# A change to a kernel

A Trainium2 kernel in raw Bass. Each change is traced through the code before it is run; then its result is given, and at the end why.

## The inputs

From the reference program:

~~~python
D_MODEL = 1024
BATCH = 1
SEQ = 256
DEPTH = 2
DEC_BATCH = 8
DEC_SEQ = 8
PAST_LEN = 2048
PAGE_SIZE = 128
HEAD_DIM = 128
DN_HEADS = 4
MOBA_HEADS = 4
DN_WIDTH = DN_HEADS * HEAD_DIM
MOBA_WIDTH = MOBA_HEADS * HEAD_DIM
MIX_WIDTH = DN_WIDTH + MOBA_WIDTH
DN_CONV = 4
DN_CHUNK = 64
MOBA_BLOCK = 256
MOBA_TOPK = 3
MOBA_QCHUNK = 32
SC_CONV = 3
FFN_CONV = 3
D_FF = 2816
N_ATT_LAYERS = (DEPTH + 1) // 2
N_CONV_LAYERS = DEPTH // 2
OFF_DN_QKV = 0
OFF_DN_Z = 3 * DN_WIDTH
OFF_DN_BETA = OFF_DN_Z + DN_WIDTH
OFF_DN_A = OFF_DN_BETA + DN_HEADS
OFF_MB_QKV = OFF_DN_A + DN_HEADS
IN_MIX_WIDTH = OFF_MB_QKV + 3 * MOBA_WIDTH
DEEPNORM_ALPHA = (2.0 * DEPTH) ** 0.25
DEEPNORM_BETA = (8.0 * DEPTH) ** -0.25
LN_EPS = 1e-5
NORM_EPS = 1e-6
NEG_INF = -1e30
kernel_name = "hybrid_gdn_moba_shortconv_step"
~~~

The reference program's inputs, by name, type and shape:

~~~text
x_prompt: float32 [1, 256, 1024]
x_sample: float32 [8, 8, 1024]
cache_k: float32 [1, 160, 128, 4, 128]
cache_v: float32 [1, 160, 128, 4, 128]
state_dn: float32 [1, 8, 4, 128, 128]
state_dn_conv: float32 [1, 8, 3, 1536]
state_sc_conv: float32 [1, 8, 2, 1024]
state_ffn_conv: float32 [2, 8, 2, 2816]
page_table: int32 [8, 16]
w_in_mix: float32 [1, 1024, 3592]
dn_conv_w: float32 [1, 4, 1536]
dn_a_log: float32 [1, 4]
dn_dt_bias: float32 [1, 4]
dn_norm_w: float32 [1, 128]
w_out_mix: float32 [1, 1024, 1024]
w_in_sc: float32 [1, 1024, 3072]
sc_conv_w: float32 [1, 3, 1024]
w_out_sc: float32 [1, 1024, 1024]
ln_mix_g: float32 [2, 1024]
ln_mix_b: float32 [2, 1024]
w_up: float32 [2, 1024, 5632]
ffn_conv_w: float32 [2, 3, 2816]
w_down: float32 [2, 2816, 1024]
ln_ffn_g: float32 [2, 1024]
ln_ffn_b: float32 [2, 1024]
~~~

## The kernel

This version passes the check below. Parts that the changes do not touch are left out, as marked.

~~~python
from contextlib import ExitStack
import concourse.bass as bass
from concourse import mybir
F32 = mybir.dt.float32
F32R = mybir.dt.float32r
I32 = mybir.dt.int32
ALU = mybir.AluOpType
ACT = mybir.ActivationFunctionType
AX = mybir.AxisListType
P = 128
D = 1024
KD = D // P
SEQ, NB, NT = 256, 8, 8
SMP = NB * NT
TOK = SEQ + SMP
H, HD = 4, 128
# ... lines 17 to 25 left out
SCALE = HD ** -0.5
# ... lines 27 to 29 left out
TILES = [(0, 128), (128, 128), (256, 64)]
# ... lines 31 to 37 left out
S_DOWN = [S_UP[0] + SLOT_FFN]
S_SC = S_DOWN[0] + SLOT_DOWN
S_SCO = S_SC + SLOT_SC
S_UP.append(S_SCO + SLOT_OUT)
S_DOWN.append(S_UP[1] + SLOT_FFN)
S_END = S_DOWN[1] + SLOT_DOWN
CREDIT = 4
PA_DN, PA_SC, PA_LMG, PA_LMB, PA_NW, PA_N = 0, 48, 72, 88, 104, 105
PB_F, PB_LFG, PB_LFB, PB_N = 0, 66, 82, 98
PC_N = 66
# ... lines 48 to 54 stand in the diff
""".split()
class Steps:
    def __init__(self, sem, names):
        self.sem, self.names, self.made = sem, names, []
        self.value = {n: i + 1 for i, n in enumerate(names)}
    def up(self, ins, name):
        self.made.append(name)
        assert self.names[len(self.made) - 1] == name, (name, len(self.made))
        ins.then_inc(self.sem, 1)
    def wait(self, eng, name):
# ... lines 65 to 115 left out
def trunk_program(nc, a, o):
    ctx = ExitStack()
    with ctx:
        def sb(name, shape, dt=F32, stack=ctx):
            return stack.enter_context(nc.sbuf_tensor(name, shape, dt))
        s = {n: ctx.enter_context(nc.semaphore(n)) for n in SEMS}
        bank = [ctx.enter_context(nc.psum_tensor(f"bank{i}", [P, 512], F32)) for i in range(8)]
# ... lines 123 to 150 left out
        keyb = sb("keyb", [P, 512], stack=sA)
# ... lines 152 to 183 left out
        eglS = sb("eglS", [P, 32], stack=s2)
        s2.close()
        s1.close()
        s3 = ExitStack()
        vring = sb("vring", [P, 4, 2, 512], stack=s3)
        sbias = sb("sbias", [P, 2, 576], stack=s3)
        pst = sb("pst", [P, 3, 8], stack=s3)
        bm = sb("bm", [P, 2], stack=s3)
        shift = sb("shift", [P, 3], stack=s3)
        dn = sb("dn", [P, 4], stack=s3)
# ... lines 194 to 199 stand in the diff
        prob = sb("prob", [P, 576], stack=s3)
# ... lines 201 to 208 stand in the diff
        orow = sb("orow", [SMP, 512], stack=s3)
        fold = sb("fold", [P, SMP], stack=s3)
        s31 = ExitStack()
        kvtok = sb("kvtok", [P, 2, 3, 512], stack=s31)
        s31.close()
        vxh = sb("vxh", [P, 2, 512], F32R, stack=s3)
        vxl = sb("vxl", [P, 2, 512], F32R, stack=s3)
        s3.close()
        sA.close()
        hh = sb("hh", [P, KF, TOK], F32R)
# ... lines 219 to 246 left out
        member = same8[:, 0:SMP:NT]
# ... lines 248 to 263 left out
        def vec(pack, row):
            return par[:, pack, row:row + 1]
# ... lines 266 to 270 left out
        pT = vr[:, 1536:3072]
        PROMPT = {0: "sums", 1: "kv0", 4: "scores", 6: "kv1", 11: "turn", 13: "values"}
        vh = hi[:, 1].rearrange("p k c -> p (k c)").rearrange("p (w j c) -> p w j c", w=2, c=512)
        vl = lo[:, 1].rearrange("p k c -> p (k c)").rearrange("p (w j c) -> p w j c", w=2, c=512)
        UNITS, VUNITS = 16, 8
        ALL, VALL = NB * UNITS, NB * VUNITS
        VALUES = {8: (1, 0), 10: (1, 1), 12: (1, 2), 14: (1, 3), 0: (2, 4), 2: (2, 5), 4: (2, 6), 5: (2, 7)}
        ROUND_V = {3: (1, 0), 5: (1, 1), 8: (1, 2), 10: (1, 3), 12: (1, 4), 14: (1, 5), 0: (2, 6), 2: (2, 7)}
        LAST_V = VALL - VUNITS
        vhs = [vh[:, 0], vh[:, 1], vxh[:, :, :]]
        vls = [vl[:, 0], vl[:, 1], vxl[:, :, :]]
# ... lines 282 to 287 stand in the diff
            if not isinstance(value, int) or value > 0:
                eng.wait_ge(s[sem], value)
        last2 = acc[:, :]
        mbh = mb[:, :].rearrange("p (c w) -> p c w", w=TOK)
        CONV = [48, 48 + 3 * KF + 3 * KD]
        REL = [32, 32 + KF + KD]
        TAIL_BANK = (4, 7, 6)
        REL_SC, CONV_SC = 32 + KF, 48 + 3 * KF
        def hraw_y(t):
            return cb[0:TILES[t][1], D * t:D * t + D]
        block = ctx.enter_context(nc.Block())
        @block.sync
        def _(sp_):
# ... lines 301 to 326 left out
            for n in range(4 * NB + 5):
# ... lines 328 to 332 left out
                if n < 4 * NB:
                    after(sp_, "kT_mm", 4 * n - 4)
# ... lines 335 to 339 left out
                for m in (2 * n - 10, 2 * n - 9):
                    if m >= 0:
                        after(sp_, "v_lo", m - 3)
# ... lines 343 to 374 left out
        def _(pool):
            made = [0]
            def link(ins):
                PO.up(ins, f"const{made[0]}")
                PO.wait(pool, f"const{made[0]}")
                made[0] += 1
            def select(x, pattern, base, cm, fill, op=ALU.is_ge):
                link(pool.affine_select(out=x, in_=x, compare_op=op, fill=fill, base=base, pattern=pattern,
                                        channel_multiplier=cm))
            link(pool.memset(ident[:], 0.0))
# ... lines 385 to 395 left out
            for src, pack, row, n in PAR:
                pool.dma_start(prows[row:row + n, pack, :], src).then_inc(s["params_in"], 16)
            pool.dma_start(dnrows[0:24, :], a["state_dn_conv"][0].rearrange("b k c -> (b k) c")).then_inc(s["hist_in"], 16)
            with nc.allow_non_contiguous_dma(reason="eight gate columns of a wide row"):
# ... lines 400 to 403 left out
            link(pool.memset(onesD[:], 1.0 / D))
            link(pool.memset(eps6[:], NORM_EPS))
            cin3 = cin[:, :].rearrange("p (c w) -> p c w", w=WD)
            PO.up(pool.memset(cin3[:, :, 0:3], 0.0), "cin_zero")
            link(pool.memset(upper[:], 1.0))
            select(upper[:], [[1, P]], 0, -1, 0.0)
            link(pool.memset(lower[:], 1.0))
            select(lower[:], [[-1, P]], -1, 1, 0.0)
            link(pool.memset(bs[:, 7, :], 1.0))
            link(pool.tensor_copy(bs[:, 0, :], ident[:]))
            for l in range(1, 7):
                z, n = 1 << l, P >> l
                link(pool.memset(bs[:, l, :], 1.0))
# ... lines 417 to 419 left out
            link(pool.tensor_sub(bdiff[:, :, :], bs[:, 1:8, :], bs[:, 0:7, :]))
            link(pool.tensor_copy(same8[:], bs[0:SMP, 3, 0:SMP]))
            link(pool.tensor_mul(upper8[:], upper[0:SMP, 0:SMP], same8[:]))
            link(pool.tensor_mul(lower8[:], lower[0:SMP, 0:SMP], same8[:]))
            link(pool.memset(ltri[:], 1.0))
            select(ltri[:], [[1, NBLK], [-1, NBLK]], -1, 0, 0.0)
            link(pool.iota(iot[:, 128:384], pattern=[[1, 256]], base=-128, channel_multiplier=-1))
            link(pool.iota(iot[:, 0:128], pattern=[[1, 128]], base=0, channel_multiplier=0))
            link(pool.iota(iot[:, 384:401], pattern=[[-PAGE, NPG + 1]], base=PAST, channel_multiplier=1))
            link(pool.tensor_copy(iof[:, 0:401], iot[:, 0:401]))
            for h in range(H):
                link(pool.tensor_scalar(promptb[:, h, :], iof[:, 128:384], SLOPES[h], None, ALU.mult))
            select(promptb[:, :, :], [[0, H], [-1, 256]], 128, 1, NEG)
            link(pool.tensor_copy(c128[:], iof[:, 0:128]))
            link(pool.memset(slope[:], SLOPES[H - 1]))
            link(pool.memset(back[:], NT * (H - 1.0)))
            for h in range(H - 1, 0, -1):
                select(slope[:], [[0, 1]], -NT * h, 1, SLOPES[h - 1])
                select(back[:], [[0, NPG + 1]], -NT * h, 1, NT * (h - 1.0))
            link(pool.tensor_sub(back[:], iof[0:32, 384:401], back[:]))
            link(pool.tensor_scalar(ownb[:], c128[0:32, 0:120], 56.0, None, ALU.subtract))
            link(pool.tensor_sub(ownb[:], ownb[:], back[:, NPG:NPG + 1].to_broadcast([32, 120])))
            link(pool.tensor_scalar(iof[0:32, 0:120], ownb[:], 0.0, NEG, ALU.is_gt, ALU.mult))
            link(pool.tensor_mul(ownb[:], ownb[:], slope[:, 0:1].to_broadcast([32, 120])))
            link(pool.tensor_add(ownb[:], ownb[:], iof[0:32, 0:120]))
# ... lines 445 to 448 left out
            PO.up(pool.tensor_copy(iof[:, 0:324].rearrange("p (c b s) -> p c b s", c=12, s=3),
                                   cin3[:, :, SEQ:SEQ + 99].rearrange("p c (b s) -> p c b s", s=11)[:, :, :, 0:3]), "dnlast")
# ... lines 451 to 469 left out
            PE.wait(pool, "ksT")
            for h in range(H):
                x = s0[:, NB * h:NB * h + NB, :]
                PO.up(pool.tensor_tensor(x, x, last(eglS[:, NB * h:NB * h + NB], HD), ALU.mult), f"s0g{h}")
            DV.wait(pool, "state1")
            pool.dma_start(o["dn_p"][0, 0].rearrange("h d v -> d h v"), t4(spr[:, :])).then_inc(s["stores"], 16)
            for h in range(H):
                DV.wait(pool, f"stS{h}")
                pool.dma_start(o["dn_s"][0, :, h].rearrange("b d v -> d b v"), s0[:, NB * h:NB * h + NB, :])\
                    .then_inc(s["stores"], 16)
# ... lines 480 to 490 stand in the diff
                queries_lo(b)
            for kv, (op, os_) in enumerate((("k_p", "k_s"), ("v_p", "v_s"))):
                AC.wait(pool, f"kvtok{3 * kv + 2}")
                pool.dma_start(o[op][0, 0].rearrange("(t p) h d -> p t (h d)", p=P), kvtok[:, kv, 0:2, :]).then_inc(s["stores"], 16)
                pool.dma_start(o[os_][0].rearrange("b t h d -> (b t) (h d)"), kvtok[0:SMP, kv, 2, :]).then_inc(s["stores"], 16)
            for n in range(LAST_V):
                pool.wait_ge(s["v_hi"], n + 1)
                pool.tensor_tensor(vls[n % 3], vring[:, n % 4], vhs[n % 3], ALU.subtract).then_inc(s["v_lo"], 1)
                b = n // VUNITS + 2
                if b < NB and n % VUNITS == 2:
# ... lines 501 to 503 left out
            def accumulate(n):
                for m in range(1, KD - 2):
# ... lines 506 to 508 left out
                    PO.up(pool.tensor_tensor(lnt[:, 0, :], xres[:, 0, :] if m == 1 else lnt[:, 0, :], xres[:, m, :],
                                             ALU.add), f"accs{n}_{m}")
# ... lines 511 to 515 left out
                    PO.up(pool.tensor_tensor(lnt[:, 1, :], lnt[:, 1, :], sq[:, m % 2, :], ALU.add), f"accq{n}_{m}")
            def normed_lo(n):
                for m in range(KD):
                    AC.wait(pool, f"lnh{n}_{m}")
                    PO.up(pool.tensor_tensor(xl[:, m, :], xres[:, m, :], xh[:, m, :], ALU.subtract), f"x{n}_{m}")
# ... lines 521 to 524 left out
            def tails(name, n, op, os_):
# ... lines 526 to 529 left out
                PO.up(pool.tensor_copy(last2[:, 0:18 * n].rearrange("p (c b s) -> p c b s", c=n, s=2),
                                       cb3[:, 0:n, SEQ:SEQ + 90].rearrange("p c (b s) -> p c b s", s=10)[:, :, :, 0:2]),
# ... lines 532 to 566 left out
        def _(act):
            def copy(out, in_):
                return act.activation(out, in_, ACT.Copy)
            def split_hi(n, p):
                act.wait_ge(s["raw_in"], 32 * n + 32)
                act.wait_ge(s["chunk_done"], 4 * n + (2 * p - 2 + CREDIT))
                copy(hi[:, p], weight(n)[:, :, 256 * p:256 * p + 256]).then_inc(s["hi_done"], 1)
# ... lines 574 to 577 left out
            for k in range(KD):
                DV.wait(act, f"xres{k}")
                AC.up(copy(xh[:, k, :], xres[:, k, :]), f"xh{k}")
            split_hi(0, 0)
            for i, n in enumerate((PA_N, PB_N, PC_N)):
                PE.wait(act, "parT")
                AC.up(copy(par[:, i, 0:n], bank[4][:, 128 * i:128 * i + n]), f"par{i}")
# ... lines 585 to 587 left out
            AC.up(copy(cin3[:, :, 259:347].rearrange("p c (b s) -> p c b s", s=11)[:, :, :, 0:3],
# ... lines 589 to 599 left out
            with act.Fori(0, 3) as i:
                def to_rows(j):
                    copy(cin[:, bass.ds((4 * i + j) * WD + 3, SEQ)], bank[j][:, 0:SEQ])
                    copy(cin[:, bass.ds((4 * i + j) * WD + 259, 88)].rearrange("p (b s) -> p b s", s=11)[:, :, 3:11],
                         bank[j][:, SEQ:TOK].rearrange("p (b t) -> p b t", t=NT)).then_inc(s["rel_act"], 1)
# ... lines 605 to 614 left out
            def to_heads(i):
                return lambda j: copy(mbh[:, 4 * i + j, :], bank[j][:, 0:TOK]).then_inc(s["rel_act"], 1)
            def l2_logs(cs):
                for c in cs:
                    PE.wait(act, f"ss{c}")
                    AC.up(act.activation(l2n[:, c, :], bank[4 + c % 4][:, 0:LD], ACT.Ln, bias=eps6[:, 0:1]), f"ssln{c}")
# ... lines 621 to 624 left out
            for g in range(3):
                PE.wait(act, f"dntail{g}")
                AC.up(copy(dnrows[32:59, 512 * g:512 * g + 512], bank[4 + g][0:27, :]), f"dntail{g}")
# ... lines 628 to 671 left out
            for u in range(2):
                ins = copy(kq[:, 256 * u:256 * u + 256].rearrange("p (a t) -> p a t", t=NT),
                           bank[5][:, :].rearrange("p (a u t) -> p a u t", u=2, t=NT)[:, :, u, :])
            AC.up(ins, "ksTsb")
            for n, (l, t) in enumerate(INV):
# ... lines 677 to 680 left out
                AC.up(copy(wsb[t][0:sz, 0:H * sz], bank[(0, 3, 6)[t]][0:sz, 0:H * sz]), f"wsb{n}")
            PE.wait(act, "vn0")
            AC.up(copy(vnew[:, :], bank[0][:, :]), "vnsb0")
            PE.wait(act, "vn2")
            AC.up(copy(vnewS, bank[7][0:SMP, :]), "vnsb2")
            PE.wait(act, "o0")
            AC.up(copy(oT[:, :, 0:128], t4(bank[1][:, :])), "oT0")
            PE.wait(act, "st0")
            PE.wait(act, "vn1")
            AC.up(copy(vnew[:, :], bank[0][:, :]), "vnsb1")
            PE.wait(act, "o1")
            AC.up(copy(oT[:, :, 128:256], t4(bank[1][:, :])), "oT1")
# ... lines 693 to 696 left out
            def o_logs(hs):
                for h in hs:
                    PE.wait(act, f"oss{h}")
                    AC.up(act.activation(qg[:, h, :], bank[6 + h % 2][:, 0:TOK], ACT.Ln, scale=1.0 / HD, bias=eps6[:, 0:1]),
                          f"oln{h}")
            def kv_rows(cs):
                for i in cs:
                    n = TILES[i % 3][1]
                    PE.wait(act, f"kvT{i}")
                    AC.up(copy(kvtok[0:n, i // 3, i % 3, :], bank[5 + i % 3][0:n, :]), f"kvtok{i}")
            def prompt(u):
# ... lines 708 to 712 left out
                if u == 3:
                    DV.wait(act, "mixo")
                    AC.up(copy(xh[:, 0:4, :], oT), "mixh_done")
# ... lines 716 to 719 left out
                if u in (8, 9):
                    for h in range(H):
# ... lines 722 to 724 left out
                        AC.up(act.activation(x, x, ACT.Exp, bias=pst[:, 0, i:i + 1], accum_out=pst[:, 1, i:i + 1]),
                              f"pexp{i}")
                if u == 12:
                    for g in range(3):
                        PE.wait(act, f"pT{g}")
                        AC.up(copy(pT[:, 512 * g:512 * g + 512], bank[5 + g][:, :]), f"pTsb{g}")
                if u == 15:
                    for t in range(2):
                        PE.wait(act, f"po{t}")
                        AC.up(copy(xh[:, 4:8, 128 * t:128 * t + 128], t4(bank[5 + t][:, :])), f"poh{t}")
                    AC.wait(act, "kvtok5")
                    AC.up(copy(voh[:, :], kvtok[0:SMP, 1, 2, :]), "voh")
            def kT_hi(n):
                act.wait_ge(s["kT_mm"], n + 1)
                after(act, "s_mm", n - 2)
# ... lines 740 to 746 stand in the diff
                if n == 2:
                    act.wait_ge(s["stores"], 16 * 11)
                copy(vhs[n % 3], vring[:, n % 4]).then_inc(s["v_hi"], 1)
            def exponentials(c):
                act.wait_ge(s["shifted"], c + 1)
                after(act, "pT_mm", c)
                act.activation(prob[0:32, 512:576], sbias[0:32, c % 2, 512:576], ACT.Exp, bias=shift[0:32, 2:3],
                               accum_out=dn[0:32, 2:3])
                for i in range(2):
                    x = slice(BLK * i, BLK * i + BLK)
                    ins = act.activation(prob[:, x], sbias[:, c % 2, x], ACT.Exp, bias=shift[:, i:i + 1],
                                         accum_out=dn[:, i:i + 1])
                ins.then_inc(s["p_exp"], 1)
            def turned(c):
                act.wait_ge(s["pT_mm"], c + 1)
                after(act, "v_mm", VUNITS * c)
                copy(pTs[:, 0:NPG, 0, :], bank[6][:, :].rearrange("p (j r) -> p j r", r=32))
                copy(pTs[0:SMP, NPG, 0, :], pTown_b).then_inc(s["pT_hi"], 1)
            def out_rows(d):
                act.wait_ge(s["v_mm"], VUNITS * d + VUNITS)
                act.wait_ge(s["recip"], d + 1)
                after(act, "o_mm", d)
                act.activation(orow[:, :], bank[5][0:SMP, :], ACT.Identity, scale=rinv[:, 2 * (d % 2) + 1:2 * (d % 2) + 2])\
                   .then_inc(s["o_row"], 1)
            def out_hi(d):
                act.wait_ge(s["o_mm"], d + 1)
                copy(xh[:, 4:8, SEQ + NT * d:SEQ + NT * d + NT], bank[6][:, 0:32].rearrange("p (h t) -> p h t", h=H))\
# ... lines 774 to 777 left out
            kT_hi(0)
            kT_hi(1)
            for b in range(NB + 2):
                for u in range(UNITS):
                    if b * UNITS + u + 2 < ALL:
                        kT_hi(b * UNITS + u + 2)
# ... lines 784 to 804 left out
            def norm(n, gpack, grow, bpack, brow):
# ... lines 806 to 812 left out
                for m in range(KD):
                    DV.wait(act, f"t2_{n}_{m}")
                    AC.up(act.activation(xres[:, m, :], hraw[:, m % 2, :], ACT.Identity, scale=vec(gpack, grow + m),
                                         bias=vec(bpack, brow + m)), f"ln{n}_{m}")
                    if n < 3:
                        AC.wait(act, f"ln{n}_{m}")
                        AC.up(copy(xh[:, m, :], xres[:, m, :]), f"lnh{n}_{m}")
            cb3 = cb[:, :].rearrange("p (c w) -> p c w", w=WF)
            def history(name, n):
                PE.wait(act, f"{name}_hist")
                PO.wait(act, f"{name}_zero")
                AC.up(copy(cb3[:, 0:n, 258:338].rearrange("p c (b s) -> p c b s", s=10)[:, :, :, 0:2],
                           bank[6][:, 0:16 * n].rearrange("p (c b k) -> p c b k", c=n, b=NB)), f"{name}_hist")
            def tails(name, n, groups):
                for g in groups:
                    w = min(512, P * n - 512 * g)
                    PE.wait(act, f"{name}_tail{g}")
                    AC.up(copy(rows[0:18, 512 * g:512 * g + w], bank[TAIL_BANK[g % 3]][0:18, 0:w]), f"{name}_tail{g}")
            def feed_forward(layer):
                base = S_UP[layer]
                act.preload_act_table(ACT.Gelu)
                with act.Fori(0, SLOT_FFN) as i:
                    for j in (0, 1):
                        chunk(i + base, j)
                        copy(cb[:, bass.ds((2 * i + j) * WF + 2, SEQ)], bank[j][:, 0:SEQ])
                        copy(cb[:, bass.ds((2 * i + j) * WF + 258, 80)].rearrange("p (b s) -> p b s", s=10)[:, :, 2:10],
                             bank[j][:, SEQ:TOK].rearrange("p (b t) -> p b t", t=NT)).then_inc(s["rel_act"], 1)
# ... lines 840 to 844 left out
                    for j in (0, 1):
                        act.wait_ge(s["h_done"], 2 * i + (KF * layer + j + 3))
                        copy(hh[:, bass.ds(2 * i + j, 1), :], hraw[:, j:j + 1, :]).then_inc(s["hh_done"], 1)
# ... lines 848 to 880 left out
            with act.Fori(0, 4) as i:
                n = i + S_SC
                for j in (0, 1):
                    chunk(n, j)
                    act.wait_ge(s["sc_prod"], 2 * i + (j + 1))
                    copy(hraw[:, j, :], bank[j][:, 0:TOK]).then_inc(s["rel_act"], 1)
                split_hi(i + (S_SC + 1), 0)
                split_hi(i + (S_SC + 1), 1)
            for n in range(S_SC + 4, S_SC + 6):
                split_hi(n + 1, 0)
                for j in range(4):
                    DV.wait(act, f"scp{4 * (n - S_SC - 4) + j}")
                    AC.up(copy(hh[:, 4 * (n - S_SC - 4) + j, :], hraw[:, j % 2, :]), f"sch{4 * (n - S_SC - 4) + j}")
# ... lines 894 to 901 left out
            for i in range(6):
                n = TILES[i // 2][1]
                PE.wait(act, f"yT{i}")
                AC.up(copy(hraw_y(i // 2)[:, 512 * (i % 2):512 * (i % 2) + 512], bank[i][0:n, :]), f"y{i}")
        @block.vector
        def _(dve):
            def split_lo(n, p):
                dve.wait_ge(s["hi_done"], 2 * n + (p + 1))
                dve.tensor_tensor(lo[:, p], weight(n)[:, :, 256 * p:256 * p + 256], hi[:, p], ALU.subtract)\
# ... lines 911 to 913 left out
            def tt(out, a_, b_, op):
                return dve.tensor_tensor(out, a_, b_, op)
# ... lines 916 to 922 left out
            DV.up(dve.scalar_tensor_tensor(out=pair[:, :], in0=two[:, :, 1], scalar=float(POOL), in1=two[:, :, 0],
                                           op0=ALU.mult, op1=ALU.add), "pages")
# ... lines 925 to 927 left out
            for k in range(KD):
                AC.wait(dve, f"xh{k}")
                DV.up(tt(xl[:, k, :], xres[:, k, :], xh[:, k, :], ALU.subtract), f"xl{k}")
# ... lines 931 to 934 left out
            with dve.Fori(0, 3) as i:
                for q in range(2):
# ... lines 937 to 939 left out
                    for r in range(4):
                        for jj in range(2):
# ... lines 942 to 951 left out
                            else:
                                ins = dve.scalar_tensor_tensor(out=y, in0=x, scalar=w, in1=y, op0=ALU.mult, op1=ALU.add)
# ... lines 954 to 957 left out
            for i, at in ((B_, 0), (X_, 4)):
                dve.tensor_copy(gates[:, i, 0:8].rearrange("p (t h) -> p t h", h=H),
                                bank[7][:, 0:16].rearrange("p (t h) -> p t h", h=8)[:, :, at:at + 4])
                ins = dve.tensor_copy(gates[0:SMP, i, 8:12], bank[7][0:SMP, 16 + at:20 + at])
# ... lines 962 to 965 left out
            DV.up(tt(g3[X_], g3[X_], dt3, ALU.add), "gxa")
# ... lines 967 to 972 left out
            dve.tensor_scalar(gates[:, L1, :], gates[:, L1, :], 1.0, None, ALU.add)
            DV.up(dve.tensor_scalar(gates[:, EB, :], gates[:, EB, :], 1.0, None, ALU.add), "gone")
# ... lines 975 to 979 left out
            DV.up(dve.scalar_tensor_tensor(out=gates[:, X_, :], in0=gates[:, X_, :], scalar=0.0, in1=gates[:, L1, :],
                                           op0=ALU.max, op1=ALU.add), "gsp")
# ... lines 982 to 993 left out
            for c in range(8):
                AC.wait(dve, f"rn{c // 4}")
                x = qkv[:, c * WF:c * WF + LD]
                ins = dve.scalar_tensor_tensor(out=x, in0=x, scalar=SCALE if c < 4 else 1.0, in1=l2n[:, c, :],
# ... lines 998 to 1000 left out
            DV.up(dve.tensor_copy(smp.rearrange("p c (b s) -> p c b s", s=NT),
                                  qk3[:, :, 259:347].rearrange("p c (b s) -> p c b s", s=11)[:, :, :, 0:NT]), "qkn")
            for t, (_, n) in enumerate(TILES):
# ... lines 1004 to 1010 left out
                tt(t4(dsc[0][0:n, 0:H * n]), t4(gcb[0:n, 0:H * n]), last(gate(GC, t, n), n), ALU.subtract)
                DV.up(tt(gate(KD_, t, n), gate(GL, t, n), gate(GC, t, n), ALU.subtract), f"cumsb{t}")
# ... lines 1013 to 1038 left out
                else:
                    kq5 = kq.rearrange("p (h b u t) -> p h b u t", h=H, b=NB, u=2)
                    for h in range(H):
                        dve.tensor_copy(kq5[:, h, :, 0, :], head(4 + h, 2).rearrange("p (b t) -> p b t", t=NT))
                        ins = tt(kq5[:, h, :, 1, :], head(h, 2).rearrange("p (b t) -> p b t", t=NT), vnew[:, 64 * h:64 * h + 64].rearrange("p (b t) -> p b t", t=NT),
                                 ALU.mult)
                    DV.up(ins, "qg2")
            for n, (l, t) in enumerate(INV):
                sz = TILES[t][1]
                w, u, v = ((0, 1, 2), (3, 4, 5), (6, 7, 7))[t]
                if l == 0:
                    PE.wait(dve, f"invw{n}")
                    PO.wait(dve, f"lm{n}")
                    tt(t4(TT[t]), mid(ident[0:sz, 0:sz], H), t4(bank[w][0:sz, 0:H * sz]), ALU.subtract)
                    DV.up(tt(t4(T_[t]), mid(ident[0:sz, 0:sz], H), t4(lmb[n % 2][0:sz, 0:H * sz]), ALU.subtract), f"inv{n}")
                else:
                    PE.wait(dve, f"invu{n}")
                    off = 256 if t == 2 else 0
                    tt(T_[t], T_[t], bank[u][0:sz, 0:H * sz], ALU.subtract)
                    DV.up(tt(TT[t], TT[t], bank[v][0:sz, off:off + H * sz], ALU.subtract), f"inv{n}")
                if (l, t) == (0, 2):
# ... lines 1060 to 1062 left out
                    DV.up(tt(rhsS, rhsS, vtok[0:SMP, 2, :], ALU.add), "rhs2")
# ... lines 1064 to 1068 left out
                    for i in range(4):
                        dve.tensor_scalar(keyb[:, PAGE * i:PAGE * i + PAGE], c128[:, :], spread[:, i:i + 1], spread[:, 4:5],
                                          ALU.subtract, ALU.mult)
# ... lines 1072 to 1077 left out
            def add_state(h):
# ... lines 1079 to 1082 left out
                tt(y[:, 0:512], y[:, 0:512], bank[bk][:, :], ALU.add)
                DV.up(tt(y[:, 512:1024], y[:, 512:1024], bank[bk + 1][:, :], ALU.add), f"stS{h}")
# ... lines 1085 to 1090 left out
            DV.up(tt(rtmp[:, :], rtmp[:, :], vtok[:, 1, :], ALU.add), "rhs1")
            apart(1)
            PE.wait(dve, "o2")
            qs = kq[:, 256:512].rearrange("p (h b t) -> p h b t", h=H, t=NT)
            DV.up(tt(oT[:, :, SEQ:TOK].rearrange("p h (b t) -> p h b t", t=NT),
                     bank[5][:, 0:256].rearrange("p (h b t) -> p h b t", h=H, t=NT), qs, ALU.add), "oT2")
# ... lines 1097 to 1101 left out
            DV.up(tt(spr[:, :], spr[:, :], bank[2][:, :], ALU.add), "state1")
# ... lines 1103 to 1106 left out
            def prompt(u):
# ... lines 1108 to 1114 left out
                if u == 4:
                    AC.wait(dve, "mixh_done")
                    DV.up(tt(xl[:, 0:4, :], oT, xh[:, 0:4, :], ALU.subtract), "mixl_done")
                if u == 5:
                    PE.wait(dve, "ps0")
                    DV.up(dve.scalar_tensor_tensor(out=pl0, in0=t4(bank[5][:, :]), scalar=SCALE, in1=promptb[:, :, 128:256],
                                                   op0=ALU.mult, op1=ALU.add), "plog0")
                if u == 6:
                    PE.wait(dve, "ps1")
                    for q in range(2):
                        ins = dve.scalar_tensor_tensor(out=pl1[:, 2 * q:2 * q + 2, :],
                                                       in0=bank[6 + q][:, :].rearrange("p (h c) -> p h c", h=2), scalar=SCALE,
                                                       in1=promptb[:, 2 * q:2 * q + 2, :], op0=ALU.mult, op1=ALU.add)
                    DV.up(ins, "plog1")
                if u in (5, 6):
                    t, x = u - 5, (pl0, pl1)[u - 5]
                    DV.wait(dve, f"plog{t}")
                    DV.up(dve.tensor_reduce(pst[:, 2, 4 * t:4 * t + 4], x, AX.X, ALU.max), f"pmaxa{t}")
# ... lines 1133 to 1135 left out
                if u in (10, 11):
                    t, x = u - 10, (pl0, pl1)[u - 10]
                    AC.wait(dve, f"pexp{4 * t + 3}")
                    DV.up(dve.reciprocal(pst[:, 2, 4 * t:4 * t + 4], pst[:, 1, 4 * t:4 * t + 4]), f"prec{t}")
                    DV.wait(dve, f"prec{t}")
                    DV.up(tt(x, x, last(pst[:, 2, 4 * t:4 * t + 4], 128 + 128 * t), ALU.mult), f"pnorm{t}")
                if u == 15:
                    for t in range(2):
                        AC.wait(dve, f"poh{t}")
                        DV.up(tt(xl[:, 4:8, 128 * t:128 * t + 128], t4(bank[5 + t][:, :]),
# ... lines 1146 to 1151 stand in the diff
                tt(fold[:, 32 * i:32 * i + 32], ident[:, 0:32], ident[:, 32:64], ALU.add)
            DV.up(tt(prob[:, 0:32], ident[:, 64:96], ident[:, 96:128], ALU.add), "foldb")
            DV.wait(dve, "foldb")
            for i in range(2):
                ins = tt(fold[:, 32 * i:32 * i + 32], fold[:, 32 * i:32 * i + 32], prob[:, 0:32], ALU.add)
            DV.up(ins, "rowc")
            DV.wait(dve, "rowc")
            rows_made = [0]
            def link(ins):
                rows_made[0] += 1
                ins.then_inc(s["row"], 1)
                dve.wait_ge(s["row"], rows_made[0])
# ... lines 1164 to 1189 stand in the diff
                ties = tie_b.rearrange("p (n m) -> p n m", m=NBLK)
                gm, gn = mid(gm_b, NBLK), last(gsum[:, :], NBLK)
                tt(wins, gm, gn, ALU.is_gt)
                link(tt(ties, gm, gn, ALU.is_equal))
                link(tt(ties, ties, ltri[:, :, :], ALU.mult))
                link(tt(wins, ties, wins, ALU.add))
                link(dve.tensor_reduce(rank_b, wins, AX.X, ALU.add))
            def shifts(c):
                link(dve.tensor_scalar(pen_b, rank_b, TOPK - 0.5, NEG, ALU.is_gt, ALU.mult))
                for g in range(4):
                    ins = tt(bmax[:, 2 * g:2 * g + 2], pen_b[:, 2 * g:2 * g + 2], bm[32 * g:32 * g + 32, :], ALU.add)
                link(ins)
                link(dve.tensor_reduce(r1[:, 0:1], bmax[:, :], AX.X, ALU.max))
                after(dve, "p_exp", c)
                for g in range(4):
                    tt(shift[32 * g:32 * g + 32, 0:2], pen_b[:, 2 * g:2 * g + 2], r1[:, 0:1].to_broadcast([32, 2]), ALU.subtract)
                dve.tensor_scalar(shift[0:32, 2:3], r1[:, 0:1], -1.0, None, ALU.mult).then_inc(s["shifted"], 1)
            def turned(c):
                dve.wait_ge(s["pT_hi"], c + 1)
                tt(pTs[:, 0:NPG, 1, :], bank[6][:, :].rearrange("p (j r) -> p j r", r=32), pTs[:, 0:NPG, 0, :], ALU.subtract)
                tt(pTs[0:SMP, NPG, 1, :], pTown_b, pTs[0:SMP, NPG, 0, :], ALU.subtract).then_inc(s["pT_lo"], 1)
            def reciprocals(c):
                x = 2 * (c % 2)
                dve.wait_ge(s["pT_mm"], c + 1)
                link(dve.tensor_reduce(rinv[:, x:x + 1], den_b, AX.X, ALU.add))
                dve.reciprocal(rinv[:, x + 1:x + 2], rinv[:, x:x + 1]).then_inc(s["recip"], 1)
            def out_lo(d):
                dve.wait_ge(s["o_hi"], d + 1)
                x = slice(SEQ + NT * d, SEQ + NT * d + NT)
                tt(xl[:, 4:8, x], bank[6][:, 0:32].rearrange("p (h t) -> p h t", h=H), xh[:, 4:8, x], ALU.subtract)\
                    .then_inc(s["o_lo"], 1)
            def v_lo(n):
                dve.wait_ge(s["v_hi"], n + 1)
                tt(vls[n % 3], vring[:, n % 4], vhs[n % 3], ALU.subtract).then_inc(s["v_lo"], 1)
            kT_lo(0)
            kT_lo(1)
            for b in range(NB + 2):
                for u in range(UNITS):
                    if b * UNITS + u + 2 < ALL:
                        kT_lo(b * UNITS + u + 2)
                    if b == 0:
# ... lines 1231 to 1238 stand in the diff
                            ranks(b - 1)
                        if u == 3:
                            shifts(b - 1)
                        if u == 7:
                            turned(b - 1)
# ... lines 1244 to 1254 stand in the diff
                        out_lo(b - 2)
                    if (b, u) == (NB - 1, 11):
                        split_lo(S_OUT, 0)
                    if u in ROUND_V:
                        n = (b - ROUND_V[u][0]) * VUNITS + ROUND_V[u][1]
                        if LAST_V <= n < VALL:
                            if n == LAST_V:
                                dve.wait_ge(s["v_lo"], LAST_V)
                            v_lo(n)
            split_lo(S_OUT, 1)
            def residual(n, m, slot):
                chunk(slot, m % 4)
                DV.up(dve.scalar_tensor_tensor(out=xres[:, m, :], in0=xres[:, m, :], scalar=ALPHA, in1=bank[m % 4][:, 0:TOK],
                                               op0=ALU.mult, op1=ALU.add), f"r{n}_{m}")
            def norm(n, following):
# ... lines 1270 to 1273 left out
                DV.up(tt(lnt[:, 3, :], bank[5][:, 0:TOK], lnt[:, 2, :], ALU.subtract), f"vara{n}")
                DV.wait(dve, f"vara{n}")
                DV.up(dve.tensor_scalar(lnt[:, 3, :], lnt[:, 3, :], 0.0, LN_EPS, ALU.max, ALU.add), f"var{n}")
                for m in range(KD):
                    ins = tt(xres[:, m, :], xres[:, m, :], lnt[:, 4, :], ALU.subtract)
# ... lines 1279 to 1310 left out
            def convolve(c, w0, nch, y, i, jj, r, base):
# ... lines 1312 to 1317 left out
                else:
                    ins = dve.scalar_tensor_tensor(out=y, in0=x, scalar=w, in1=y, op0=ALU.mult, op1=ALU.add)
                ins.then_inc(s["conv_step"], 1)
            def padded(x):
                return x.rearrange("p (b s) -> p b s", s=10)[:, :, 0:NT]
            def feed_forward(layer):
                base = S_UP[layer]
                w0 = P + PB_F if layer == 0 else 2 * P
                with dve.Fori(0, SLOT_FFN) as i:
# ... lines 1327 to 1332 left out
                    for j in (0, 1):
                        dve.wait_ge(s["gelu_done"], 2 * i + (KF * layer + j + 1))
                        chunk(i + base, 2 + j)
                        tt(hraw[:, j, 0:SEQ], acc[:, WF * j:WF * j + SEQ], bank[2 + j][:, 0:SEQ], ALU.mult)
                        tt(hraw[:, j, SEQ:TOK].rearrange("p (b t) -> p b t", t=NT), padded(acc[:, WF * j + 258:WF * j + 338]),
                           bank[2 + j][:, SEQ:TOK].rearrange("p (b t) -> p b t", t=NT), ALU.mult).then_inc(s["h_done"], 1)
                    for j in (0, 1):
                        dve.wait_ge(s["hh_done"], 2 * i + (KF * layer + j + 1))
                        tt(hl[:, bass.ds(2 * i + j, 1), :], hraw[:, j:j + 1, :], hh[:, bass.ds(2 * i + j, 1), :], ALU.subtract)\
# ... lines 1342 to 1350 left out
            with dve.Fori(0, 4) as i:
                split_lo(i + (S_SC + 1), 0)
                for j in (0, 1):
                    dve.wait_ge(s["rel_act"], 2 * i + (REL_SC + j + 1))
                    chunk(i + S_SC, 2 + j)
                    tt(cb[:, bass.ds((2 * i + j) * WF + 2, SEQ)], hraw[:, j, 0:SEQ], bank[2 + j][:, 0:SEQ], ALU.mult)
                    tt(cb[:, bass.ds((2 * i + j) * WF + 258, 80)].rearrange("p (b s) -> p b s", s=10)[:, :, 2:10],
                       hraw[:, j, SEQ:TOK].rearrange("p (b t) -> p b t", t=NT),
                       bank[2 + j][:, SEQ:TOK].rearrange("p (b t) -> p b t", t=NT), ALU.mult).then_inc(s["sc_prod"], 1)
# ... lines 1360 to 1366 left out
            for i in range(2):
                n = S_SC + 4 + i
                for j in range(4):
# ... lines 1370 to 1376 left out
                    tt(hraw[:, m % 2, 0:SEQ], y[:, 0:SEQ], bank[j][:, 0:SEQ], ALU.mult)
                    DV.up(tt(hraw[:, m % 2, SEQ:TOK].rearrange("p (b t) -> p b t", t=NT), padded(y[:, 258:338]),
                             bank[j][:, SEQ:TOK].rearrange("p (b t) -> p b t", t=NT), ALU.mult), f"scp{m}")
                    AC.wait(dve, f"sch{m}")
                    DV.up(tt(hl[:, m, :], hraw[:, m % 2, :], hh[:, m, :], ALU.subtract), f"schl{m}")
# ... lines 1382 to 1390 left out
        def _(pe):
            def mm(out, lhsT, rhs, start=True, stop=True, **kw):
                return pe.matmul(out, lhsT, rhs, start=start, stop=stop, **kw)
# ... lines 1394 to 1396 left out
            for k in range(KD):
                if k >= 4:
                    DV.wait(pe, f"xres{k - 4}")
                for t, (at, n) in enumerate(TILES):
                    ins = pe.transpose(bank[k % 4][:, at:at + n], xtok[0:n, t, P * k:P * k + P], ident[0:n, 0:n])
# ... lines 1402 to 1437 left out
            for t, (at, n) in enumerate(TILES):
                for k in range(KD):
                    ins = mm(bank[7][0:n, 8 * t:8 * t + 8], xres[:, k, at:at + n], wba[:, k, :], k == 0, k == KD - 1)
# ... lines 1441 to 1508 left out
            for l in range(7):
# ... lines 1510 to 1534 left out
                if l:
                    for n, t in todo:
# ... lines 1537 to 1539 left out
                        for h in range(H):
                            q = slice(sz * h, sz * h + sz)
# ... lines 1542 to 1544 left out
            def new_values(t, rhs):
                for h in range(H):
                    q = slice(P * h, P * h + P)
                    ins = mm(bank[0][:, q], TT[t][:, q], rhs[:, q])
                PE.up(ins, f"vn{t}")
            def outputs(t):
                AC.wait(pe, f"vnsb{t}")
                for h in range(H):
                    q = slice(P * h, P * h + P)
# ... lines 1554 to 1557 left out
                for h in range(H):
                    q = slice(P * h, P * h + P)
# ... lines 1560 to 1582 left out
            for h in range(H):
                q = slice(P * h, P * h + P)
# ... lines 1585 to 1602 left out
            def kv_rows(cs):
                for i in cs:
                    at, n = TILES[i % 3]
                    for h in range(H):
                        ins = pe.transpose(bank[5 + i % 3][0:n, P * h:P * h + P], mbh[:, 4 + 4 * (i // 3) + h, at:at + n],
                                           ident[:, :])
                    PE.up(ins, f"kvT{i}")
            def prompt(stage):
                if stage == "sums":
# ... lines 1612 to 1615 left out
                if stage == "scores":
                    AC.wait(pe, "kvtok2")
                    for h in range(H):
                        ins = mm(bank[5][:, P * h:P * h + P], mbh[:, h, 0:P], mbh[:, 4 + h, 0:P])
                    PE.up(ins, "ps0")
                    for h in range(H):
                        ins = mm(bank[6 + h // 2][:, 256 * (h % 2):256 * (h % 2) + 256], mbh[:, h, P:2 * P],
                                 mbh[:, 4 + h, 0:2 * P])
# ... lines 1624 to 1645 left out
            def transpose(n):
                g, h = divmod(n, H)
                x = (g + 1) % 2
                if h == 0:
                    pe.wait_ge(s[f"k_in{x}"], 64 * (g // 2 + 1))
                after(pe, "kT_lo", n - 2)
                for j in range(4):
                    ins = pe.transpose(bank[n % 3][:, P * j:P * j + P], kring[:, x, j, P * h:P * h + P], ident[:, :])
                ins.then_inc(s["kT_mm"], 1)
            def score(n):
# ... lines 1656 to 1667 stand in the diff
                for h in range(H):
                    ins = mm(own_b, qpf[:, b % 2, 32 * h:32 * h + 32], mbh[:, 4 + h, SEQ:TOK], h == 0, h == H - 1)
                ins.then_inc(s["own_mm"], 1)
            def turn(c):
                pe.wait_ge(s["p_exp"], c + 1)
                pe.wait_ge(s["own_biased"], c + 1)
                after(pe, "o_lo", c - 1)
                for j in range(4):
                    pe.transpose(bank[6][:, P * j:P * j + P], prob[:, P * j:P * j + P], ident[:, :])
                pe.transpose(pTown_b, prob[0:32, 512:576], ident[0:32, 0:32])
                mm(den_b, fold[:, :], dn[:, :]).then_inc(s["pT_mm"], 1)
            def values(n):
                d, w = divmod(n, VUNITS)
                if w == 0:
                    after(pe, "o_row", d)
                    pe.wait_ge(s["pT_lo"], d + 1)
# ... lines 1684 to 1693 left out
            def outputs_of(d):
                pe.wait_ge(s["o_row"], d + 1)
                pe.wait_ge(s["pT_lo"], min(d + 2, NB))
                after(pe, "o_lo", d)
                for h in range(H):
                    ins = mm(bank[6][:, NT * h:NT * h + NT], orow[:, P * h:P * h + P], fold[0:SMP, NT * h:NT * h + NT])
# ... lines 1700 to 1702 left out
            for b in range(NB + 2):
                for u in range(UNITS):
                    n = b * UNITS + u
# ... lines 1706 to 1809 left out
            for i in range(6):
                at, n = TILES[i // 2]
                for c in range(4):
                    m = 4 * (i % 2) + c
                    AC.wait(pe, f"ln3_{m}")
                    ins = pe.transpose(bank[i][0:n, P * c:P * c + P], xres[:, m, at:at + n], ident[:, :])
# ... lines 1816 to 1819 left out
_OUTS = [("y_p", (1, SEQ, D)), ("y_s", (NB, NT, D)), ("k_p", (1, 1, SEQ, H, HD)), ("v_p", (1, 1, SEQ, H, HD)),
         ("k_s", (1, NB, NT, H, HD)), ("v_s", (1, NB, NT, H, HD)), ("dn_p", (1, 1, H, HD, HD)),
# ... lines 1822 to 1834 left out
~~~

## The check

Each version is built for the chip and then run in the instruction-level simulator with its race detector on. The run must end, and the outputs must be finite and agree with the reference within bounds. A version can fail by a data race, a semaphore race, a deadlock, NaN or inf, wrong values, a read of memory that it has not written, or a refusal by the build. The simulator fills memory that was never written with NaN and refuses most reads of bytes that still belong to an earlier tile.

## Change 1, to the kernel above

~~~diff
--- before.py
+++ after.py
@@ -48,7 +48,7 @@
 SEMS = """
 params_in xtok_in hist_in wba_in pt_in raw_in k_in0 k_in1 v_in0 v_in1 v_in2 v_in3 s0_in0 stores
 hi_done lo_done chunk_done rel_act conv_step
-kT_mm kT_hi kT_lo q_fp q_hi q_lo s_mm biased summed own_mm own_biased row shifted p_exp pT_mm pT_hi pT_lo recip
+kT_mm kT_hi kT_lo q_fp q_hi q_lo s_mm bias_hi summed biased own_mm own_biased row shifted p_exp pT_mm pT_hi pT_lo recip
 v_hi v_lo v_mm o_row o_mm o_hi o_lo
 gelu_done h_done hh_done hid_ready sc_prod
 pe_step act_step dve_step pool_step
@@ -194,6 +194,7 @@
         rinv = sb("rinv", [SMP, 4], stack=s3)
         r1 = sb("r1", [32, 4], stack=s3)
         gsum = sb("gsum", [32, NBLK], stack=s3)
+        gs = sb("gs", [P, 4], stack=s3)
         bmax = sb("bmax", [32, NBLK + 1], stack=s3)
         rk = sb("rk", [32, NBLK * NBLK], stack=s3)
         kring = sb("kring", [P, 2, 4, 512], stack=s3)
@@ -201,8 +202,7 @@
         kTh = sb("kTh", [P, 3, 512], F32R, stack=s3)
         kTl = sb("kTl", [P, 3, 512], F32R, stack=s3)
         qpf = sb("qpf", [P, 2, 160], stack=s3)
-        qph = sb("qph", [P, 2, 128], F32R, stack=s3)
-        qpl = sb("qpl", [P, 2, 128], F32R, stack=s3)
+        qp = sb("qp", [P, 2, 4 * 168], F32R, stack=s3)
         pTs = sb("pTs", [P, NPG + 1, 2, 32], F32R, stack=s3)
         voh = sb("voh", [SMP, 512], F32R, stack=s3)
         vol = sb("vol", [SMP, 512], F32R, stack=s3)
@@ -282,6 +282,11 @@
         own_b, pTown_b, den_b = bank[7][0:32, 0:SMP], bank[7][0:SMP, 64:96], bank[7][0:SMP, 96:100]
         gm_b, tie_b, rank_b, pen_b = (bank[7][0:32, i:i + n] for i, n in
                                       ((128, NBLK), (136, NBLK * NBLK), (200, NBLK), (208, NBLK)))
+        glo_b = [bank[7][0:32, 216 + 4 * e:220 + 4 * e] for e in range(2)]
+        def query_rows(b, at):
+            return qp[:, b % 2, :].rearrange("p (h r) -> p h r", r=168)[:, :, at:at + NT]
+        def query_fp(b):
+            return qpf[:, b % 2, :].rearrange("p (h r) -> p h r", r=40)[:, :, 0:NT]
         def place(page):
             return page % 4 * 4 + page // 4
         def after(eng, sem, value):
@@ -480,11 +485,10 @@
             def queries(b):
                 after(pool, "own_mm", b - 1)
                 after(pool, "s_mm", UNITS * (b - 1))
-                pool.tensor_copy(qpf[:, b % 2, :].rearrange("p (h r) -> p h r", r=40)[:, :, 0:NT],
-                                 mbh[:, 0:H, SEQ + NT * b:SEQ + NT * b + NT]).then_inc(s["q_fp"], 1)
+                pool.tensor_copy(query_fp(b), mbh[:, 0:H, SEQ + NT * b:SEQ + NT * b + NT]).then_inc(s["q_fp"], 1)
             def queries_lo(b):
                 pool.wait_ge(s["q_hi"], b + 1)
-                pool.tensor_tensor(qpl[:, b % 2, :], qpf[:, b % 2, 0:128], qph[:, b % 2, :], ALU.subtract).then_inc(s["q_lo"], 1)
+                pool.tensor_tensor(query_rows(b, 96), query_fp(b), query_rows(b, 32), ALU.subtract).then_inc(s["q_lo"], 1)
             DV.wait(pool, "rowc")
             for b in range(2):
                 queries(b)
@@ -740,7 +744,7 @@
                 copy(kTh[:, n % 3, :], bank[n % 3][:, :]).then_inc(s["kT_hi"], 1)
             def queries(b):
                 act.wait_ge(s["q_fp"], b + 1)
-                copy(qph[:, b % 2, :], qpf[:, b % 2, 0:128]).then_inc(s["q_hi"], 1)
+                copy(query_rows(b, 32), query_fp(b)).then_inc(s["q_hi"], 1)
             def v_hi(n):
                 act.wait_ge(s[f"v_in{n % 4}"], 32 * (n // 4 + 1))
                 after(act, "v_mm", n - 2)
@@ -1146,6 +1150,7 @@
                                  xh[:, 4:8, 128 * t:128 * t + 128], ALU.subtract), f"pol{t}")
                     AC.wait(dve, "voh")
                     DV.up(tt(vol[:, :], kvtok[0:SMP, 1, 2, :], voh[:, :], ALU.subtract), "vol")
+            dve.memset(qp[:, :, :].bitcast(F32), 0.0)
             DV.up(dve.memset(qpf[:, :, :], 0.0), "rowc0")
             dve.memset(dn[:, :], 0.0)
             for i in range(2):
@@ -1164,26 +1169,38 @@
             def kT_lo(n):
                 dve.wait_ge(s["kT_hi"], n + 1)
                 tt(kTl[:, n % 3, :], bank[n % 3][:, :], kTh[:, n % 3, :], ALU.subtract).then_inc(s["kT_lo"], 1)
-            def bias(b, g):
-                dve.wait_ge(s["s_mm"], b * UNITS + (4 * g + 4))
+            def bias(b, pr):
+                dve.wait_ge(s["s_mm"], b * UNITS + (8 * pr + 8))
                 after(dve, "p_exp", b - 1)
-                q = slice(32 * g, 32 * g + 32)
-                dve.scalar_tensor_tensor(out=sbias[q, b % 2, 0:512], in0=bank[3 + g % 2][0:32, :], scalar=SCALE,
-                                         in1=keyb[q, :], op0=ALU.mult, op1=ALU.add).then_inc(s["biased"], 1)
-            def sums(b, g):
-                dve.tensor_reduce(gsum[:, 2 * g:2 * g + 2], bank[3 + g % 2][0:32, :].rearrange("p (n k) -> p n k", n=2),
-                                  AX.X, ALU.add).then_inc(s["summed"], 1)
+                q = slice(64 * pr, 64 * pr + 64)
+                dve.scalar_tensor_tensor(out=sbias[q, b % 2, 0:512], in0=bank[3 + pr][0:64, :], scalar=SCALE,
+                                         in1=keyb[q, :], op0=ALU.mult, op1=ALU.add).then_inc(s["bias_hi"], 1)
+            def bias_lo(b, pr):
+                dve.tensor_reduce(gs[:, 2 * pr:2 * pr + 2], bank[3 + pr][:, :].rearrange("p (n k) -> p n k", n=2), AX.X, ALU.add)\
+                   .then_inc(s["summed"], 1)
+                dve.wait_ge(s["bias_hi"], 2 * b + (pr + 1))
+                q = slice(64 * pr, 64 * pr + 64)
+                dve.scalar_tensor_tensor(out=sbias[q, b % 2, 0:512], in0=bank[3 + pr][64:128, :], scalar=SCALE,
+                                         in1=sbias[q, b % 2, 0:512], op0=ALU.mult, op1=ALU.add).then_inc(s["biased"], 1)
             def own_bias(b):
                 dve.wait_ge(s["own_mm"], b + 1)
                 dve.scalar_tensor_tensor(out=sbias[0:32, b % 2, 512:576], in0=own_b, scalar=SCALE,
                                          in1=ownb[:, SMP - NT - NT * b:2 * SMP - NT - NT * b], op0=ALU.mult, op1=ALU.add)\
                    .then_inc(s["own_biased"], 1)
             def maxima(c):
-                dve.wait_ge(s["biased"], 4 * c + 4)
                 dve.wait_ge(s["own_biased"], c + 1)
                 dve.tensor_reduce(bmax[:, NBLK:NBLK + 1], sbias[0:32, c % 2, 512:576], AX.X, ALU.max)
+                dve.wait_ge(s["summed"], 2 * c + 2)
+                for e in range(2):
+                    ins = dve.tensor_copy(glo_b[e], gs[64 + 32 * e:96 + 32 * e, :])
+                link(ins)
+                for e in range(2):
+                    ins = tt(gsum[:, :].rearrange("p (r e n) -> p r e n", e=2, n=2)[:, :, e, :],
+                             glo_b[e].rearrange("p (r n) -> p r n", n=2),
+                             gs[32 * e:32 * e + 32, :].rearrange("p (r n) -> p r n", n=2), ALU.add)
+                link(ins)
+                dve.wait_ge(s["biased"], 2 * c + 2)
                 dve.tensor_reduce(bm[:, :], sbias[:, c % 2, 0:512].rearrange("p (n k) -> p n k", n=2), AX.X, ALU.max)
-                dve.wait_ge(s["summed"], 4 * c + 4)
                 link(dve.tensor_copy(gm_b, gsum[:, :]))
             def ranks(c):
                 wins = rk[:, :].rearrange("p (n m) -> p n m", m=NBLK)
@@ -1231,8 +1248,8 @@
                         prompt(u)
                     if 1 <= b <= NB:
                         if u == 0:
-                            bias(b - 1, 3)
-                            sums(b - 1, 3)
+                            bias(b - 1, 1)
+                            bias_lo(b - 1, 1)
                         if u == 1:
                             maxima(b - 1)
                         if u == 2:
@@ -1244,11 +1261,10 @@
                         if u == 8:
                             reciprocals(b - 1)
                     if b < NB:
-                        g, at = divmod(u - 4, 4)
-                        if g >= 0 and at == 0:
-                            bias(b, g)
-                        if g >= 0 and at == 1:
-                            sums(b, g)
+                        if u == 8:
+                            bias(b, 0)
+                        if u == 9:
+                            bias_lo(b, 0)
                         if u == 15:
                             own_bias(b)
                     if u == 10 and 2 <= b:
@@ -1656,12 +1672,17 @@
                 x, g, h = n // UNITS % 2, n // H, n % H
                 pe.wait_ge(s["q_lo"], n // UNITS + 1)
                 pe.wait_ge(s["kT_lo"], n + 1)
-                if h == 0:
-                    after(pe, "summed", g - 1)
-                out = bank[3 + g % 2][0:32, :]
-                mm(out, qph[:, x, 32 * h:32 * h + 32], kTh[:, n % 3, :], h == 0, False)
-                mm(out, qpl[:, x, 32 * h:32 * h + 32], kTh[:, n % 3, :], False, False)
-                mm(out, qph[:, x, 32 * h:32 * h + 32], kTl[:, n % 3, :], False, h == H - 1).then_inc(s["s_mm"], 1)
+                if h == 0 and g % 2 == 0:
+                    after(pe, "biased", g // 2 - 1)
+                out, e = bank[3 + g // 2 % 2], g % 2
+                w = qp[:, x, 160 * h + 32 * (1 - e):160 * h + 32 * (1 - e) + 128]
+                first, done = e == 0 and h == 0, e == 1 and h == H - 1
+                if not done:
+                    mm(out[:, :], w, kTh[:, n % 3, :], first, False)
+                ins = mm(out[0:64, :], w[:, 0:64], kTl[:, n % 3, :], False, False)
+                if done:
+                    ins = mm(out[:, :], w, kTh[:, n % 3, :], False, True)
+                ins.then_inc(s["s_mm"], 1)
             def own_scores(b):
                 after(pe, "recip", b)
                 after(pe, "pT_lo", b)
~~~

### Trace

1. Hunks in order.
- SEMS: adds `bias_hi`.
- SBUF: adds `gs` [P,4]. `qph` and `qpl` become `qp` [P,2,672] F32R.
- Helpers: `glo_b` at bank 7 columns 216..223, `query_rows`, `query_fp`.
- Pool: `queries` and `queries_lo` use the strided views.
- ACT: `queries` writes `query_rows(b, 32)`.
- DVE setup: memset of `qp` through a F32 bitcast.
- DVE: `bias`/`sums` become `bias`/`bias_lo` per pair of page groups. `maxima` combines `gs` through bank 7.
- DVE schedule: pair 0 at u=8 and u=9, pair 1 at u=0 of the next b.
- PE `score`: 128-wide windows of `qp`, banks 3 and 4 per pair, wait on `biased`.

2. Do the windows put each head in its rows? Hi is at 168h+32..39 and lo at 168h+96..103. `w` starts at 160h+32(1-e). For e=0, hi sits at window column 8h and lo at 64+8h; for e=1, at 32+8h and 96+8h. For h=3, e=0 the window is 512..640, inside 672. Intrusion by neighbours: lo of head h-1 ends at 168h-64, and the lowest start is 160h; for h=3 that is 440 against 480. Hi of head h+1 starts at 168h+200, past the highest end of 160h+160. Each window therefore holds one head only and zeros elsewhere.

3. Who writes those zeros? `dve.memset(qp[:, :, :].bitcast(F32), 0.0)` covers both halves and precedes the signalling `rowc0` and `rowc` instructions. Pool waits `rowc` before `q_fp`, ACT waits `q_fp`, Pool waits `q_hi`, and PE waits `q_lo`. The zeros come before the first matmul read, and later b rewrite exactly the same 8-column runs. Whether the builder objects to a F32 zero fill of F32R bytes is not shown; the Trainium skill does not say. Zero loses nothing when rounded.

4. Reuse of `qp` half b%2: Pool's `queries` waits `s_mm` >= 16(b-1), so every score of b-2 is complete before `q_fp` releases ACT and later Pool. For b=2 that is 16, exactly batch 0. The views are [P,4,8] on both sides of copy and subtract.

5. Accumulation. Pair 0 units n=0..7: n=0 starts with the full 128-row matmul, `first` true, then the 64-row kTl product. Units 1..6 do full then partial without start. Unit 7 has `done` true: partial, then full with stop. The start write covers all four quadrants, and the PSUM page of the Trainium skill says first_mm clears the bits over the bank and written quadrants, after which matmuls without it add where the bit is set. Nothing restarts the group midway. Rows 0..63 get qh·kh+qh·kl and rows 64..127 get ql·kh, the same three terms as before. Rows of the other e receive zeros.

6. Can PE overwrite a bank still being read? For pair index k=g//2, the bank is 3+k%2 and the wait is `biased` >= k-1. k=2 (unit 16) needs 1: pair 0's `bias_lo`, the last reader. k=15 needs 14, thus pairs 0..13 done. `bias` and the sum reduction precede the `biased` instruction on DVE, a strict FIFO. The first writes to full banks 3 and 4 follow `q_lo`, which follows the earlier DVE work before `rowc` and ACT's `queries`.

7. Does the coarser wait lock? Pair k-2 is complete at unit 8(k-1), and DVE handles it at schedule positions 8(k-1) and 8(k-1)+1, while PE needs it at unit 8k. Seven units of lead remain. `bias(b,0)` waits `s_mm` 16b+8 at u=8, the same alignment the old g=1 bias had; `bias(b,1)` waits 16b+16 at u=0 of b+1, the old g=3 alignment. The PE loop interior is left out; any remaining wait on `summed` there cannot be seen.

8. Counts. `bias_hi`: pair (b,pr) waits 2b+pr+1, and the increments follow that order. b=0: 1 then 2; b=3: 7 then 8; b=7: 15 then 16. The wait sits between the first write of `sbias[q]` and its re-read as `in1`, which the DVE read-after-write needs. `summed` and `biased` at `maxima(c)` are 2c+2: batch c+1's first increment is at u=9, after `maxima(c)` at u=1. For c=7 both reach 16.

9. Rows and sums. sbias partitions 64pr+32e+8h+t equal 32g+8h+t with g=2pr+e. `gs` columns 2pr+n, seen as (r e n) in `gsum`, land at 2(2pr+e)+n = 2g+n, the old column. Lo sums come from `gs[64+32e:96+32e]`, hi sums from `gs[32e:32e+32]`, both with row 8h+t. Ranking input is the old sum up to rounding order.

10. New operand legality. `bias_lo` reads one PSUM input from partition 64 and one SBUF input. The `gsum` add has `glo_b` in PSUM and `gs` in SBUF, so only one tensor comes from PSUM and there are never two SBUF inputs in different quadrants. The copy into `glo_b` is 4-byte. `pen_b` ends at 215, and 216..223 overlaps none of `own_b`, `pTown_b`, `den_b`, `gm_b`, `tie_b`, `rank_b` and `pen_b`.

11. Is bank 7 quiet when `glo_b` is touched? `own_mm` c was awaited in `own_bias(c)`. `turn(c)` needs `p_exp` c+1, which needs `shifted` after `maxima(c)`. `own_scores(c+1)` has `after(pe, "recip", b)`, so it needs reciprocals(c), later still. ACT's read of `pTown_b` for c-1 ended before `turned(c-1)` passed `pT_hi`. No overlap is possible on this printed path.

12. RAW and WAR inside `maxima`: the wait on `summed` precedes the reads of `gs`; the link after the copies precedes the adds; the link after the adds precedes the `gm_b` copy; `biased` precedes the `bm` reduction. `bias_lo(c+1,0)` writes `gs` after those links. `sbias` half reuse still waits `p_exp` b-1.

13. Space: `gs` adds 16 bytes and `qp` 5376-2048 = 3328, in all 3344 bytes per partition in `s3` before any padding. The total cannot be formed, and `s3` overlays the closed stacks `s1` and `s2`. The shift moves `pTs` through `vxl` over other old bytes; the left-out layout decides whether an early writer meets a live reader.

14. Weighing: no printed line gives a fault. The riskiest new access is PE's full-bank write to banks 3 and 4, closed by `after(pe, "biased", g // 2 - 1)`; the bank 7 scratch is closed by the `recip` and `p_exp` waits. Remaining risk is the shifted overlay, the total space and the bitcast fill. The forecast is a pass.

Verdict before the run: it passes the check (chance of passing: 77 in 100).

### Result

The version passed the check. It also gave the right result on a Trainium2 chip.

## Why change 1 passed

A near version failed with a data race:

~~~text
RaceCondition: Single-core race (core 0)
READ(gs) without proper synchronization with prior op WRITE(gs) which is DVE instruction #276, but this READ is only synchronized with DVE instructions through #275.
Prior Instruction I-6552 : DVE TensorReduce out=[dt.float32@gs_set+2:[[4, 128], [1, 2]]] in=[dt.float32@bank4_set:[[512, 128], [256, 2], [1, 256]]] op=AluOpType.add axis=AxisListType.X 
Current Instruction I-6559 : DVE TensorCopy out=[dt.float32@bank7_set+216:[[512, 32], [1, 4]]] in=[dt.float32@gs_set+256:[[4, 32], [1, 4]]] 
~~~

From that version to this one:

~~~diff
--- before.py
+++ after.py
@@ -49,5 +49,5 @@
 params_in xtok_in hist_in wba_in pt_in raw_in k_in0 k_in1 v_in0 v_in1 v_in2 v_in3 s0_in0 stores
 hi_done lo_done chunk_done rel_act conv_step
-kT_mm kT_hi kT_lo q_fp q_hi q_lo s_mm bias_hi biased own_mm own_biased row shifted p_exp pT_mm pT_hi pT_lo recip
+kT_mm kT_hi kT_lo q_fp q_hi q_lo s_mm bias_hi summed biased own_mm own_biased row shifted p_exp pT_mm pT_hi pT_lo recip
 v_hi v_lo v_mm o_row o_mm o_hi o_lo
 gelu_done h_done hh_done hid_ready sc_prod
@@ -1177,5 +1177,6 @@
                                          in1=keyb[q, :], op0=ALU.mult, op1=ALU.add).then_inc(s["bias_hi"], 1)
             def bias_lo(b, pr):
-                dve.tensor_reduce(gs[:, 2 * pr:2 * pr + 2], bank[3 + pr][:, :].rearrange("p (n k) -> p n k", n=2), AX.X, ALU.add)
+                dve.tensor_reduce(gs[:, 2 * pr:2 * pr + 2], bank[3 + pr][:, :].rearrange("p (n k) -> p n k", n=2), AX.X, ALU.add)\
+                   .then_inc(s["summed"], 1)
                 dve.wait_ge(s["bias_hi"], 2 * b + (pr + 1))
                 q = slice(64 * pr, 64 * pr + 64)
@@ -1190,4 +1191,5 @@
                 dve.wait_ge(s["own_biased"], c + 1)
                 dve.tensor_reduce(bmax[:, NBLK:NBLK + 1], sbias[0:32, c % 2, 512:576], AX.X, ALU.max)
+                dve.wait_ge(s["summed"], 2 * c + 2)
                 for e in range(2):
                     ins = dve.tensor_copy(glo_b[e], gs[64 + 32 * e:96 + 32 * e, :])
~~~

The easiest place to break is `gs`. The reduction for pair 1 writes it, and `maxima` soon reads it on the same engine. The rule fits the message, and the VectorE page, which says the DRAIN after every DVE op does not make a same-engine read-after-write safe: the checker wants a completion increment that the reader waits for, or an explicit drain.

In the near version the reduction had no increment. The message pairs I-6552, writing `gs_set+2` from bank 4, with the copy I-6559, reading `gs_set+256`, which is partition 64. The read was synchronized only through #275, likely the `bias(b, 1)` instruction whose `bias_hi` was awaited, while the reduction was #276. The `biased` wait stood after the copies.

Here `.then_inc(s["summed"], 1)` and `dve.wait_ge(s["summed"], 2 * c + 2)` close that pair: two reductions per batch, 2 for c=0 and 16 for c=7. The `link` calls order the copies, the adds and the `gm_b` copy. The PE side is held by `after(pe, "biased", g // 2 - 1)`.

On a chip the near version is not run. `bias_lo`'s second instruction and the `bmax` reduction stand between write and read, and the VectorE page measured that one intervening DVE op removed the stale read, so its harm there is unclear.

The trace in hindsight. Step 12 decided it: "the wait on `summed` precedes the reads of `gs`". Step 8 gave its count, 2c+2, and noted that the next batch's first increment is at u=9, after `maxima` at u=1. Recounted, the window columns and the wait values up to 16 hold. One detail of step 7 is false: only pair 0 is handled at the two positions 8(k-1) and 8(k-1)+1, while pair 1's `bias` and `bias_lo` both stand at u=0 of the next b, so its lead is eight units and the conclusion stands. Step 13 left the total space and the shifted overlay open, and step 3 left the bitcast fill open; the pass settles them for the build and the simulator, and the correct chip result agrees. Step 7 rested on the left-out PE loop for any remaining wait; the run ended, so no such wait blocks it. Step 6 likewise took earlier use of banks 3 and 4 from partly hidden code.

To carry over. When a reduction's result is later combined on the same VectorE queue, check that a wait for an increment of the reduction or of a later VectorE instruction, or an explicit drain, stands before the first read, not after it.
